# A change to a kernel

A Trainium2 kernel in raw Bass. Each change is traced through the code before it is run; then its result is given, and at the end why.

## The inputs

From the reference program:

~~~python
D_MODEL = 2048
BATCH = 1
SEQ = 256
DEPTH = 1
CHUNK = 64
MIX_WIDTH = D_MODEL
CONV_CH = MIX_WIDTH // 2
SSM_CH = MIX_WIDTH - CONV_CH
CONV_WIDTH = 31
SSM_GROUP_WIDTH = 16
SSM_GROUPS = SSM_CH // SSM_GROUP_WIDTH
SSM_STATE = 64
IN_COLS = 2 * CONV_CH + 2 * SSM_CH
N_GROUPS = 4
EXPERTS_PER_GROUP = 8
TOP_K = 2
D_EXPERT = 512
EPS = 1e-6
kernel_name = 'hymba_conformer_s5_hmoe_trunk'
~~~

The reference program's inputs, by name, type and shape:

~~~text
x: float32 [1, 256, 2048]
c: float32 [1, 2048]
w_ada: float32 [1, 2048, 12288]
b_ada: float32 [1, 12288]
norm1_g: float32 [1, 2048]
w_in: float32 [1, 2048, 4096]
conv_w: float32 [1, 31, 1024]
conv_b: float32 [1, 1024]
conv_ln_g: float32 [1, 1024]
conv_ln_b: float32 [1, 1024]
ssm_a_re: float32 [1, 64, 64]
ssm_a_im: float32 [1, 64, 64]
ssm_b_re: float32 [1, 64, 64, 16]
ssm_b_im: float32 [1, 64, 64, 16]
ssm_c_re: float32 [1, 64, 16, 64]
ssm_c_im: float32 [1, 64, 16, 64]
ssm_d: float32 [1, 1024]
ssm_log_dt: float32 [1, 64]
out_norm_conv_g: float32 [1, 1024]
out_norm_ssm_g: float32 [1, 1024]
w_out: float32 [1, 2048, 2048]
norm2_g: float32 [1, 2048]
router_group_w: float32 [1, 2048, 4]
router_group_b: float32 [1, 4]
router_expert_w: float32 [1, 4, 2048, 8]
router_expert_b: float32 [1, 4, 8]
exp_w_gate: float32 [1, 4, 8, 2048, 512]
exp_w_up: float32 [1, 4, 8, 2048, 512]
exp_w_down: float32 [1, 4, 8, 512, 2048]
final_norm_g: float32 [2048]
~~~

## The kernel

This version passes the check below. Parts that the changes do not touch are left out, as marked.

~~~python
import math
from contextlib import ExitStack
import concourse.bass as bass
from concourse import mybir
ALU = mybir.AluOpType
ACT = mybir.ActivationFunctionType
AX = mybir.AxisListType
F32 = mybir.dt.float32
I32 = mybir.dt.int32
U32 = mybir.dt.uint32
P = 128
D = 2048
T = 256
TT = T // P
KD = D // P
CH = 1024
CT_ = CH // P
TAPS = 31
PAD = TAPS - 1
G, HG, S = 64, 16, 64
PAIRS = G // 2
QUADS = PAIRS // 4
HALF = T // 2
NG, NE, F = 4, 8, 512
EXP = NG * NE
SLOTS = 64
HALF_SLOTS = SLOTS // TT
BE = 4
NB = EXP // BE
JOBS = (T // SLOTS) * NB
N = 512
EPS = 1e-6
# ... lines 33 to 38 left out
RING = 12
UNIT = 2048
# ... lines 41 to 76 left out
RING_PAIRS = RING // 2
assert len(JOB_LOADS) == D_UNITS // 2 and len(JOB_LOADS) % RING_PAIRS == 0
STEPS = [(pr, stage, u) for pr in range(2) for stage in range(2) for u in range(4)]
def trunk(nc, a, out):
    ctx = ExitStack()
    with ctx:
        def sb(name, shape, dt=F32):
            return ctx.enter_context(nc.sbuf_tensor(name, shape, dt))
        def sem(name):
            return ctx.enter_context(nc.semaphore(name))
        ring = sb("ring", [P, RING, UNIT])
        KB = 256
        arena = sb("arena", [P, 122 * KB])
        def at(kb, words, parts=P):
            o = int(kb * KB)
            return arena[0:parts, o:o + words]
# ... lines 93 to 95 left out
        uT = at(48, 8 * KB).rearrange("p (c t) -> p c t", c=CT_)
# ... lines 97 to 110 left out
        bdiag = at(114, 8 * KB).rearrange("p (c r g h) -> p c r g h", c=2, r=PAIRS, g=2)
        conv = at(16, 8 * KB).rearrange("p (c t) -> p c t", c=CT_)
        sq = at(56, 8 * KB).rearrange("p (c t) -> p c t", c=CT_)
# ... lines 114 to 120 stand in the diff
        gtmp = at(90, 4 * KB).rearrange("p (b n) -> p b n", b=2)
        xT = at(16, 16 * KB).rearrange("p (k t) -> p k t", k=KD)
        x1p = at(32, 16 * KB).rearrange("p (t k q) -> p t k q", t=TT, k=KD)
        acc = x1
# ... lines 125 to 128 left out
        onehot = at(63, KB)
        pick = at(62, KB)
# ... lines 131 to 137 left out
        ident = sb("ident", [P, P])
        iota = sb("iota", [P, SLOTS])
# ... lines 140 to 143 left out
        mod = sb("mod", [P, 6, KD])
# ... lines 145 to 147 left out
        ss = sb("ss", [P, 8])
        rstd = sb("rstd", [P, 4])
# ... lines 150 to 161 left out
        steps = at(62, HALF)
        place = [int(94 * KB)]
        def small(shape, dt_=F32, parts=P):
            words = math.prod(shape)
            v = arena[0:parts, place[0]:place[0] + words]
            place[0] += words
            if dt_ != F32:
                v = v.bitcast(dt_)
            if len(shape) == 2:
                v = v.rearrange("p (a b) -> p a b", a=shape[0])
            if len(shape) == 3:
                v = v.rearrange("p (a b c) -> p a b c", a=shape[0], b=shape[1])
# ... lines 174 to 180 stand in the diff
        place = [int(92 * KB)]
        lg = small([TT, NG + EXP])
        gp = small([TT, 8])
        top = small([TT, 8])
        topi = small([TT, 8], U32)
        etop = small([TT, 8])
        etopi = small([TT, 8], U32)
        rt = small([TT, 16])
        rank = small([TT, EXP])
        rankc = small([TT, BE])
        counts = small([EXP])
# ... lines 192 to 194 left out
        wr = at(118, KD * (NG + EXP)).rearrange("p (k e) -> p k e", k=KD)
# ... lines 196 to 199 left out
        lbias = at(121.75, NG + EXP)
# ... lines 201 to 207 left out
        ps = ctx.enter_context(nc.psum_tensor("ps", [P, 8, N], F32))
# ... lines 209 to 211 left out
        consumed = sem("units_consumed")
# ... lines 213 to 225 left out
        vec_order = sem("vector_order")
# ... lines 227 to 254 left out
        ada_copied = sem("ada_part_copied")
# ... lines 256 to 266 left out
        rbias_landed = sem("router_bias_landed")
# ... lines 268 to 293 left out
        out_done = sem("out_chunk_done")
        x1_ready = sem("x1_chunk_ready")
        x1_squares = sem("x1_squares")
        n2_var = sem("norm2_variance")
        n2_root = sem("norm2_root")
        n2_rstd = sem("norm2_rstd")
# ... lines 300 to 303 left out
        x1_turned = sem("x1_turned")
        x1_kept = sem("x1_transposes_stored")
        x1_last_kept = sem("x1_last_transposes_stored")
        x1_permuted = sem("x1_permuted")
# ... lines 308 to 310 left out
        logits_done = sem("logits_done")
        logits_biased = sem("logits_biased")
        logits_turned = sem("logits_turned")
# ... lines 314 to 319 stand in the diff
        pick_order = sem("picks_order")
        picks_ready = sem("picks_ready")
        wpicks_ready = sem("weighted_picks_ready")
        gathered = sem("tokens_gathered")
        tok_even = sem("tokens_even_stored")
        tok_odd = sem("tokens_odd_stored")
# ... lines 326 to 358 left out
        C_ORDER = [(n, q) for n in range(3) for q in (0, 1)] + [(n, q) for n in range(3) for q in (2, 3)] \
            + [(3, q) for q in range(4)]
        C_LIST = []
# ... lines 362 to 366 left out
        C_BASE = A_UNITS + B_UNITS
        OUT_AT = [C_BASE + C_LIST.index(("out", m)) for m in range(16)]
# ... lines 369 to 372 left out
        OUT_BANKS = [(0, 1), (4, 5), (2, 3), (0, 1)]
# ... lines 374 to 378 left out
        def load_pair(load, first=False):
# ... lines 380 to 395 left out
        def load_count(load, first=False):
# ... lines 397 to 401 left out
        def _(sp):
# ... lines 403 to 435 left out
            for x, (kind, m) in enumerate(C_LIST):
# ... lines 437 to 440 left out
                c, q = C_ORDER[m]
                if m == 8:
                    sp.wait_ge(side_done, QUADS)
                    sp.dma_start(x1, a["x"][0].rearrange("(t p) d -> p t d", p=P)).then_inc(x_again, 16)
                    sp.wait_ge(parts_ready, 3)
                    for i, part in enumerate((4, 3)):
                        sp.dma_start(col(ab_dram[i]), mod[:, part, :]).then_inc(ab_stored, 16)
                if m == 9:
                    sp.wait_ge(ab_stored, 32)
                    sp.wait_ge(z_ready, 2)
# ... lines 451 to 458 stand in the diff
                        src = (w_gate, w_up)[stage][2 * pr + x, :, u * UNIT:(u + 1) * UNIT]
                        sp.dma_start(ring[:, 2 * m + x, :], src).then_inc(landed[2 * m + x], 16)
            def halved_load():
# ... lines 462 to 468 stand in the diff
                    src = (w_gate, w_up)[stage][2 * pr + x, :, u * UNIT:(u + 1) * UNIT]
                    sp.dma_start(EXTRA_HALVES[half], src).then_inc(extra_landed[HALVED - RING_PAIRS], 16)
            def job_loads(j, e0, loads, first=False):
                for load in loads:
                    stage, pr, u2, x = JOB_LOADS[load]
                    e = e0 + (2 * pr + x)
                    if first and load < HALVED:
                        signal = extra_landed[load - RING_PAIRS]
# ... lines 477 to 483 stand in the diff
                    elif first and load == AGAIN:
                        signal = extra_landed[1]
                        sp.wait_ge(consumed, CONSUMED + 2 * (RING_PAIRS + 2))
                    elif first and load < AGAIN + 1 + RING_PAIRS:
                        signal = landed[2 * load_pair(load)]
                        sp.wait_ge(consumed, units_gone(load - RING_PAIRS - 1))
                    else:
                        signal = landed[2 * load_pair(load)]
                        sp.wait_ge(consumed, j * D_UNITS + units_gone(load - RING_PAIRS))
                    if stage < 2:
                        w = (w_gate, w_up)[stage]
                        src = w[bass.ds(e, 1), :, u2 * 2 * UNIT:(u2 + 1) * 2 * UNIT].rearrange("e p n -> (e p) n")
                    else:
                        src = w_down[bass.ds(e, 1), u2 * 2 * P:(u2 + 1) * 2 * P, :].rearrange("e (p i) n -> (e p) (i n)", i=2)
                    sp.dma_start(load_place(load, first), src).then_inc(signal, 16)
            def last_units(j, e0):
                for q in LAST_GROUPS:
                    sp.wait_ge(consumed, j * D_UNITS + units_gone(2 * q + 1 - RING_PAIRS))
                    for half in range(2):
                        for load in (2 * q, 2 * q + 1):
                            stage, pr, u2, x = JOB_LOADS[load]
                            e = e0 + (2 * pr + x)
                            src = w_down[bass.ds(e, 1), u2 * 2 * P:(u2 + 1) * 2 * P, :].rearrange("e (p i) n -> i (e p) n", i=2)
# ... lines 507 to 514 stand in the diff
            job_loads(0, 0, DOWN, True)
            job_loads(1, BE, HIDDEN)
            with sp.Fori(1, NB - 1) as j:
                job_loads(j, j * BE, DOWN)
                job_loads(j + 1, j * BE + BE, HIDDEN)
            sp.wait_ge(jobs_ready, 1)
            j_last = sp.value_load(job_last[0:1, 0:1], min_val=NB - 1, max_val=JOBS - 1)
            with sp.If(j_last > NB - 1):
                with sp.Fori(NB - 1, j_last) as j:
                    e0 = sp.value_load(jobi[0:1, bass.ds(j, 1)], min_val=0, max_val=EXP - BE)
# ... lines 525 to 537 left out
        def _(pe):
            mm = nc.tensor.matmul
            def tr(dst, src, k):
                return nc.tensor.transpose(dst, src, ident[0:k, 0:k])
            def arrived(n):
                pe.wait_ge(landed[n % RING], 16 * (n // RING + 1))
                return n % RING
# ... lines 545 to 777 left out
            def out_units(ms):
                for m in ms:
                    c, q = C_ORDER[m]
                    s = arrived(OUT_AT[m])
                    src, k0 = (uT, 4 * q - 8) if q >= 2 else (conv, 4 * q)
                    if m == 0:
                        pe.wait_ge(chunk_stored, 16)
                        pe.wait_ge(ada_copied, 11)
                        pe.wait_ge(yc_ready, CT_)
                    if m == 2:
                        pe.wait_ge(drive_read, QUADS)
                    if m == 4:
                        pe.wait_ge(side_stored, QUADS)
                        pe.wait_ge(sum_kept, 3)
                    if m == 6:
# ... lines 793 to 800 stand in the diff
                                      ring[:, s, kk * N:(kk + 1) * N], start=first, stop=end, skip_group_check=True)
# ... lines 802 to 829 stand in the diff
            channel_sum(3)
            out_units([4, 5, 6, 7])
            pe.wait_ge(ab_landed, 16)
            tr(ps[:, 6, 0:2 * KD], ab_rows, 2 * KD).then_inc(ab_turned, 1)
            out_units([8, 9])
# ... lines 835 to 841 stand in the diff
            mm(ps[:, 5, 0:NG + EXP], ones, wrbs, start=True, stop=True).then_inc(lbias_done, 1)
            logits(0)
            logits(1)
            s = arrived(GATE2_AT[KD - 1])
            pe.wait_ge(rolled, KD)
            pe.wait_ge(x1_ready, 6)
            for j in range(4):
# ... lines 849 to 867 stand in the diff
                chosen = pick.rearrange("p (r t x s) -> p r t x s", r=2, t=TT, x=2)
                for k in (2 * i, 2 * i + 1):
                    if k >= 2:
                        pe.wait_ge((tok_even, tok_odd)[k % 2], j * 8 + k // 2)
                    for t in range(TT):
                        for x in range(2):
                            half = slice(64 * x, 64 * x + 64)
                            dst = ps[half, 6 + k % 2, 0:T].rearrange("p (r x t s) -> p r x t s", r=2, x=2, t=TT)
                            last = mm(dst[:, :, :, t, :], x1p[:, t, k, half], chosen[:, :, t, :, :], start=True, stop=True,
                                      skip_group_check=True)
                            if t == 1:
                                last.then_inc(gathered, 1)
            def weights(j, m, first=False):
# ... lines 881 to 883 left out
                elif m % 2 == 0:
                    for load in (m, m + 1):
                        if first and load < HALVED:
                            pe.wait_ge(extra_landed[load - RING_PAIRS], 16)
                        elif first and load == HALVED:
                            pe.wait_ge(extra_landed[load - RING_PAIRS], 32)
                        elif first and load == AGAIN:
                            pe.wait_ge(extra_landed[1], 32)
                        else:
                            pe.wait_ge(landed[2 * load_pair(load, first)], j * 64 + load_count(load, first))
            def last_halves(m):
                for load in (m - 1, m):
# ... lines 896 to 901 stand in the diff
                if pr == 1 and u == 0:
                    if stage == 0:
# ... lines 904 to 906 left out
                weights(j, i, first)
                for kk in range(4):
                    for x in range(2):
                        unit = job_unit(i, x, first)
                        k = 4 * u + kk
# ... lines 912 to 915 left out
                        if kk == 3:
                            last.then_inc(consumed, 1)
# ... lines 918 to 964 left out
            def job(j):
# ... lines 966 to 971 left out
                for i in range(16):
                    gate_up(j + 1, i)
                    if i == 0:
                        pe.wait_ge(down_stored, j * 8 + 8)
                        pe.wait_ge(tok_even, j * 8 + 16)
                        pe.wait_ge(tok_odd, j * 8 + 16)
                    if i < 8 and i % 2 == 0:
                        combine(j, i // 2)
                    if i == 8:
                        turn_hidden(j + 1, 0)
# ... lines 982 to 994 stand in the diff
                if i == 9:
                    turn_picks(0)
# ... lines 997 to 1015 left out
        def _(act):
# ... lines 1017 to 1177 left out
            for g in range(STEPS_B):
# ... lines 1179 to 1185 left out
                if g == 25:
                    act.wait_ge(parts_ready, 1)
                    act.dma_start(col(gate_dram[0]), mod[:, 2, :]).then_inc(gate_stored, 16)
            side(86)
            act.wait_ge(gate_stored, 16)
            act.dma_start(gate1, gate_dram[0:1, :].to_broadcast([P, D])).then_inc(gate_landed, 16)
            act.wait_ge(gated, 1)
            A(sq, uT, ACT.Square).then_inc(squares, 1)
            act.wait_ge(sums, 4)
            act.wait_ge(scaled, 1)
            A(stat[:, 1, :], ps[:, 7, 0:T], ACT.Sqrt, bias=eps[:, :]).then_inc(sum_kept, 1)
            def turned(n, h):
# ... lines 1198 to 1215 stand in the diff
            permute_x1(0)
            square_x1(1)
            permute_x1(1)
            for c in range(3):
                for h in range(2):
                    turned(c, h)
                if c == 0:
# ... lines 1223 to 1241 stand in the diff
                  bias=mod[:, 3, k:k + 1]).then_inc(tok_odd, 1)
            def gate_silus(j, pr):
                act.wait_ge(gate_done, j * 2 + pr + 1)
                A(silu, ps[:, 0, :], ACT.Silu).then_inc(gate_silu, 1)
            def store_hidden(j, pr):
                act.wait_ge(hidden_turned, j * 2 + pr + 1)
                nc.scalar.copy(hidT[pr].rearrange("p j s -> p (j s)"), ps[:, 2 - 2 * pr, :]).then_inc(hidden_stored, 1)
            def job(j):
                store_hidden(j, 1)
                for k in range(1, KD, 2):
                    odd_tokens(j + 1, k)
                gate_silus(j + 1, 0)
# ... lines 1254 to 1260 stand in the diff
            act.dma_start(gate2, gate_dram[1:2, :].to_broadcast([P, D])).then_inc(gate2_landed, 16)
            store_hidden(0, 0)
            gate_silus(0, 1)
            act.wait_ge(consumed, CONSUMED + RING + 3)
            act.dma_start(fgain, a["final_norm_g"].rearrange("(o d) -> o d", o=1).to_broadcast([P, D])).then_inc(gain_landed, 16)
# ... lines 1266 to 1287 left out
        def _(pool):
            gp_ = nc.gpsimd
            n = [0]
            def link(ins):
                n[0] += 1
                ins.then_inc(pool_order, 1)
                pool.wait_ge(pool_order, n[0])
# ... lines 1295 to 1336 left out
            columns(1)
            diagonal(6)
            columns(2)
# ... lines 1340 to 1345 stand in the diff
            pool.wait_ge(counts_ready, 1)
            rounds = JOBS // NB
            most, flag, pos, e0, r0 = (jb[:, i, :] for i in range(5))
# ... lines 1349 to 1351 left out
            for r in range(rounds):
                rb = slice(r * NB, (r + 1) * NB)
                if r:
                    link(gp_.tensor_scalar(over, counts, float(r * HALF_SLOTS), None, ALU.is_gt))
# ... lines 1356 to 1385 left out
        def _(dve):
            V = nc.vector
            n = [0]
            def link(ins):
                n[0] += 1
                ins.then_inc(vec_order, 1)
                dve.wait_ge(vec_order, n[0])
# ... lines 1393 to 1604 left out
            for c in range(CT_):
                V.scalar_tensor_tensor(uT[:, c, :], uT[:, c, :], vT[:, 3, c:c + 1], stat[:, 1, :], ALU.mult,
                                       ALU.mult).then_inc(ys_ready, 1)
            def roll(first, last):
                for i in range(first, last):
                    n, unit = GATE2_AT[i], ring[:, GATE2_AT[i] % RING, :]
                    dve.wait_ge(landed[n % RING], 16 * (n // RING + 1))
                    if i == 0:
                        V.tensor_scalar(unit, unit, ccol[:, 0:1], None, ALU.mult).then_inc(rolled, 1)
                    else:
# ... lines 1615 to 1626 stand in the diff
            V.tensor_copy(ab, ps[:, 6, 0:2 * KD]).then_inc(ab_kept, 1)
            dve.wait_ge(ab_kept, 1)
# ... lines 1629 to 1631 left out
            residual(0)
            roll(6, 10)
            residual(1)
            dve.wait_ge(wr_ready, 1)
            scale, shift = (ab[:, i * KD:(i + 1) * KD].unsqueeze(2).to_broadcast([P, KD, NG + EXP]) for i in range(2))
            link(V.tensor_tensor(wrb, wr, shift, ALU.mult))
            link(V.tensor_reduce(wrbs, wrb.rearrange("p k e -> p e k"), AX.X, ALU.add))
            V.tensor_tensor(wr, wr, scale, ALU.mult).then_inc(weights_ready, 1)
# ... lines 1640 to 1710 stand in the diff
            def picks(j, e0, first_rank):
                block = rank[:, :, bass.ds(e0, BE)].rearrange("p t (r x) -> p r t x", r=2)
                if first_rank is None:
                    V.tensor_copy(by_pair, block).then_inc(pick_order, 1)
# ... lines 1715 to 1726 stand in the diff
                V.tensor_tensor(slots(wpick), slots(onehot), ranks.unsqueeze(2).to_broadcast(each),
                                ALU.mult).then_inc(wpicks_ready, 1)
                dve.wait_ge(wpicks_ready, j + 1)
            def even_tokens(j, i):
                k = 2 * i
                dve.wait_ge(gathered, j * 2 * KD + 2 * k + 2)
                V.tensor_scalar(xT[:, k, :], ps[:, 6, 0:T], mod[:, 4, k:k + 1],
                                mod[:, 3, k:k + 1], ALU.mult, ALU.add).then_inc(tok_even, 1)
# ... lines 1735 to 1762 left out
            def listed_picks(j):
                e0 = dve.value_load(jobi[0:1, bass.ds(j, 1)], min_val=0, max_val=EXP - BE)
                dve.wait_ge(tok_odd, j * 8)
                picks(j, e0, jobtab[:, 1, bass.ds(j, 1)])
# ... lines 1767 to 1775 stand in the diff
            hidden(0, 1)
            dve.wait_ge(gate2_landed, 16)
            with dve.Fori(0, NB - 2) as j:
                job(j, lambda: counted_picks(j + 2))
            def first_listed():
                dve.wait_ge(jobs_ready, 1)
                e0 = dve.value_load(jobi[0:1, NB:NB + 1], min_val=0, max_val=EXP - BE)
                dve.wait_ge(tok_odd, NB * 8)
                picks(NB, e0, jobtab[:, 1, NB:NB + 1])
# ... lines 1785 to 1828 left out
~~~

## The check

Each version is built for the chip and then run in the instruction-level simulator with its race detector on. The run must end, and the outputs must be finite and agree with the reference within bounds. A version can fail by a data race, a semaphore race, a deadlock, NaN or inf, wrong values, a read of memory that it has not written, or a refusal by the build. The simulator fills memory that was never written with NaN and refuses most reads of bytes that still belong to an earlier tile. The race detector takes semaphore waits and drains, with what follows from them, as order. Queue order serves between TensorE's matmuls and transposes, except in the row-tile case below; on another engine it does not order a compute instruction's write after an earlier compute instruction's read, whatever the distance. It also counts as data races, when nothing orders them, two engines on one PSUM bank and 32-partition quadrant, reads included; two matmuls from different row tiles of one tiling mode into one bank and quadrant; and two Pool instructions in which different Q7 cores both read or both write the same 16 partitions, the cores being counted from each operand's start partition. A wait on an engine's compute instruction covers its earlier compute instructions. Most reads of SBUF or PSUM bytes last written under another tensor's name are refused, padding included.

## Change 1, to the kernel above

~~~diff
--- before.py
+++ after.py
@@ -114,7 +114,7 @@
         stat = at(114, 2 * T).rearrange("p (n t) -> p n t", n=2)
         mean_w = at(116, P)
         csum = at(117, T)
-        x1sq = at(24, N)
+        x1sq = at(56, N)
         x1T = at(0, 16 * KB).rearrange("p (k t) -> p k t", k=KD)
         x1 = at(66, 16 * KB).rearrange("p (t d) -> p t d", t=TT)
         gate1 = at(82, 8 * KB)
@@ -174,7 +174,8 @@
             return v
         before = small([P])
         ones = small([P])
-        lgT = small([T], parts=NG + EXP)
+        lgT = small([T], parts=P)
+        fold = small([NG + EXP])
         sel = small([TT, 3, EXP])
         comb = small([TT, EXP])
         assert place[0] <= 98 * KB
@@ -314,6 +315,9 @@
         exp_in = sem("router_exp_in")
         exp_done = sem("router_exp_done")
         sel_ready = sem("selection_ready")
+        first_picks = sem("first_token_tile_picks_ready")
+        ahead = sem("first_token_tile_gathered")
+        ahead_kept = sem("first_token_tile_stored")
         rank_done = sem("rank_done")
         counts_ready = sem("counts_ready")
         jobs_ready = sem("jobs_ready")
@@ -451,8 +455,8 @@
                     sp.dma_start(ab_rows, ab_dram.rearrange("i (k p) -> (i k) p", p=P)).then_inc(ab_landed, 16)
                 start(n, ring[:, n % RING, :].rearrange("p (k n) -> p k n", k=4),
                       w_out[:, 4 * q:4 * q + 4, c * N:(c + 1) * N])
-            def first_units():
-                for m in range(RING_PAIRS):
+            def first_units(steps):
+                for m in steps:
                     pr, stage, u = STEPS[m]
                     for x in range(2):
                         slot_free(D_BASE + 2 * m + x)
@@ -462,7 +466,7 @@
                 stage, pr, u2, x = JOB_LOADS[HALVED]
                 for half in range(2):
                     if half == 0:
-                        sp.wait_ge(out_done, 4)
+                        sp.wait_ge(out_done, 5)
                     else:
                         sp.wait_ge(x1_ready, 2 * 4)
                     u = 2 * u2 + half
@@ -477,7 +481,7 @@
                         if load == RING_PAIRS:
                             sp.wait_ge(side_done, QUADS)
                         else:
-                            sp.wait_ge(logits_done, 1)
+                            sp.wait_ge(logits_done, 2)
                     elif first and load < AGAIN:
                         signal = landed[2 * load_pair(load, first)]
                         sp.wait_ge(consumed, CONSUMED + 2 * (load - HALVED - 1) + 2)
@@ -507,8 +511,9 @@
                             slot = 2 * load_pair(load) + half
                             sp.dma_start(ring[:, slot, :], src[half]).then_inc(landed[slot], 16)
             HIDDEN, DOWN = range(0, 16), range(16, 24)
-            first_units()
+            first_units(range(3))
             job_loads(0, 0, [RING_PAIRS], True)
+            first_units(range(3, RING_PAIRS))
             halved_load()
             job_loads(0, 0, [RING_PAIRS + 1], True)
             job_loads(0, 0, HIDDEN[HALVED + 1:], True)
@@ -793,8 +798,6 @@
                         pe.wait_ge(ys_ready, CT_)
                     for kk in range(4):
                         for t in range(TT):
-                            if m == 12 and kk == 0:
-                                pe.wait_ge(x1_ready, t + 1)
                             first = q == 0 and kk == 0
                             end = q == 3 and kk == 3
                             last = mm(ps[:, OUT_BANKS[c][t], :], src[:, k0 + kk, t * P:(t + 1) * P],
@@ -802,28 +805,67 @@
                     last.then_inc(consumed, 1)
                     if q == 3:
                         pe.drain().then_inc(out_done, 1)
-            def turn_x1(n):
-                for t in range(TT):
+            def last_chunk(t, ms, between):
+                for m in ms:
+                    c, q = C_ORDER[m]
+                    s = arrived(OUT_AT[m])
+                    src, k0 = (uT, 4 * q - 8) if q >= 2 else (conv, 4 * q)
+                    if m == 12:
+                        pe.wait_ge(x1_ready, t + 1)
+                    for kk in range(4):
+                        between(m, kk)
+                        last = mm(ps[:, OUT_BANKS[c][t], :], src[:, k0 + kk, t * P:(t + 1) * P],
+                                  ring[:, s, kk * N:(kk + 1) * N], start=(q == 0 and kk == 0), stop=(q == 3 and kk == 3))
+                    if t == 1:
+                        last.then_inc(consumed, 1)
+                    if q == 3:
+                        pe.drain().then_inc(out_done, 1)
+            def turn_x1(n, tiles=range(TT)):
+                for t in tiles:
                     pe.wait_ge(x1_ready, 2 * n + t + 1)
                     for h in range(2):
-                        if n:
+                        if n and t == 0:
                             pe.wait_ge(x1_kept, 2 * n + h - 1)
-                        else:
+                        elif n == 0:
                             pe.wait_ge(ab_kept, 1)
                         for i in range(2):
                             k = 4 * n + 2 * h + i
                             last = tr(ps[:, 6 + h, i * T + t * P:i * T + (t + 1) * P], x1[:, t, k * P:(k + 1) * P], P)
-                        if t == 1:
+                        if t == 1 or n == 3:
                             last.then_inc(x1_turned, 1)
-            def logits(n):
+            def logits(n, tiles=slice(0, T)):
                 for k in range(4 * n, 4 * n + 4):
-                    if k < 14:
+                    if n < 3:
                         pe.wait_ge(x1_kept, k // 2 + 1)
-                    else:
-                        pe.wait_ge(x1_last_kept, 1)
-                    last = mm(ps[0:NG + EXP, 4, 0:T], wr[:, k, :], x1T[:, k, :], start=(k == 0), stop=(k == KD - 1),
+                    odd = 64 * (k % 2)
+                    last = mm(ps[odd:odd + NG + EXP, 4, tiles], wr[:, k, :], x1T[:, k, tiles], start=(k < 2), stop=(k >= KD - 2),
                               skip_group_check=True)
                 return last
+            def last_logits(t):
+                pe.wait_ge(x1_kept, 6 + t + 1)
+                pe.wait_ge(x1_last_kept, t + 1)
+                logits(3, slice(t * P, (t + 1) * P)).then_inc(logits_done, 1)
+            def turn_logits(t):
+                pe.wait_ge(logits_biased, 2 * t + 2)
+                mm(ps[:, 5, 64 + 64 * t:64 + 64 * t + NG + EXP], lgT[:, t * P:(t + 1) * P], fold, start=True,
+                   stop=True).then_inc(logits_turned, 1)
+            def rank_tokens(t):
+                pe.wait_ge(sel_ready, t + 1)
+                mm(ps[:, 5, 192 + 32 * t:224 + 32 * t], before, sel[:, t, 2, :], start=True, stop=True).then_inc(rank_done, 1)
+            def gather_ahead(k):
+                if k == 0:
+                    pe.wait_ge(first_picks, 1)
+                    pe.wait_ge(x1_permuted, 7)
+                    pe.wait_ge(x1_ready, 7)
+                    pe.wait_ge(ada_copied, 12)
+                if k >= 3:
+                    pe.wait_ge(ahead_kept, k - 2)
+                bank = (0, 2, 3)[k % 3]
+                chosen = pick.rearrange("p (r t x s) -> p r t x s", r=2, t=TT, x=2)
+                for x in range(2):
+                    half = slice(64 * x, 64 * x + 64)
+                    mm(ps[half, bank, 0:P].rearrange("p (r x s) -> p r x s", r=2, x=2), x1p[:, 0, k, half], chosen[:, :, 0, :, :],
+                       start=True, stop=True, skip_group_check=True).then_inc(ahead, 1)
             out_units([0, 1, 2])
             side(86)
             out_units([3])
@@ -835,7 +877,7 @@
             turn_x1(0)
             out_units([10, 11])
             turn_x1(1)
-            out_units([12, 13])
+            last_chunk(0, (12, 13), lambda m, kk: None)
             turn_x1(2)
             pe.wait_ge(weights_ready, 1)
             pe.wait_ge(token_consts, 1)
@@ -849,19 +891,46 @@
                 last = mm(ps[32 * j:32 * j + 32, 3, :], ones[:, 0:32], ring[:, s, j * N:(j + 1) * N], start=True, stop=True)
             last.then_inc(gate2_summed, 1)
             pe.drain().then_inc(ada_done, 1)
-            out_units([14, 15])
-            logits(2)
-            turn_x1(3)
-            logits(3).then_inc(logits_done, 1)
-            pe.wait_ge(logits_biased, 1)
-            for t in range(TT):
-                last = tr(ps[:, 1, t * 64:t * 64 + NG + EXP], lgT[:, t * P:(t + 1) * P], NG + EXP)
-            last.then_inc(logits_turned, 1)
-            pe.wait_ge(sel_ready, 1)
-            mm(ps[:, 2, 0:EXP], before, sel[:, 0, 2, :], start=True, stop=True)
-            mm(ps[:, 2, EXP:2 * EXP], before, sel[:, 1, 2, :], start=True, stop=True)
-            mm(ps[:, 2, 2 * EXP:3 * EXP], ones, sel[:, 0, 2, :], start=True, stop=True)
-            mm(ps[:, 2, 3 * EXP:4 * EXP], ones, sel[:, 1, 2, :], start=True, stop=True).then_inc(rank_done, 1)
+            last_chunk(0, (14, 15), lambda m, kk: None)
+            def first_tile(m, kk):
+                if (m, kk) == (12, 1):
+                    logits(2)
+                if (m, kk) == (12, 2):
+                    turn_x1(3, [0])
+                if (m, kk) == (13, 0):
+                    last_logits(0)
+                if (m, kk) == (13, 2):
+                    turn_logits(0)
+                if (m, kk) == (15, 1):
+                    rank_tokens(0)
+            last_chunk(1, range(12, 16), first_tile)
+            for k in range(2):
+                gather_ahead(k)
+            turn_x1(3, [1])
+            gather_ahead(2)
+            last_logits(1)
+            turn_logits(1)
+            for k in range(3, 11):
+                gather_ahead(k)
+            rank_tokens(1)
+            for k in range(11, KD):
+                gather_ahead(k)
+            mm(ps[:, 4, 0:EXP], ones, sel[:, 0, 2, :], start=True, stop=True)
+            mm(ps[:, 4, EXP:2 * EXP], ones, sel[:, 1, 2, :], start=True, stop=True).then_inc(rank_done, 1)
+            def gather_rest(i):
+                if i == 0:
+                    pe.wait_ge(picks_ready, 1)
+                    pe.wait_ge(x1_permuted, 8)
+                    pe.wait_ge(x1_last_kept, 2)
+                    pe.wait_ge(x1_kept, 8)
+                chosen = pick.rearrange("p (r t x s) -> p r t x s", r=2, t=TT, x=2)
+                for k in (2 * i, 2 * i + 1):
+                    if k >= 2:
+                        pe.wait_ge((tok_even, tok_odd)[k % 2], k // 2)
+                    for x in range(2):
+                        half = slice(64 * x, 64 * x + 64)
+                        mm(ps[half, 6 + k % 2, 0:P].rearrange("p (r x s) -> p r x s", r=2, x=2), x1p[:, 1, k, half],
+                           chosen[:, :, 1, :, :], start=True, stop=True, skip_group_check=True).then_inc(gathered, 1)
             def gather(j, i):
                 if i == 0:
                     pe.wait_ge(picks_ready, j + 1)
@@ -896,6 +965,8 @@
                     pe.wait_ge(landed[2 * load_pair(load) + 1], 16 * (ROUNDS + 2))
             def gate_up(j, i, first=False):
                 pr, stage, u = STEPS[i]
+                if first and i == 0:
+                    pe.wait_ge(ahead_kept, KD)
                 if pr == 0 and stage == 0:
                     pe.wait_ge(tok_even, j * 8 + 2 * u + 2)
                     pe.wait_ge(tok_odd, j * 8 + 2 * u + 2)
@@ -982,13 +1053,12 @@
                     if i == 9:
                         pe.wait_ge(added, j * 8 + 8)
                         turn_picks(j + 1)
-            pe.wait_ge(x1_permuted, 8)
-            gather(0, 0)
-            gather(0, 1)
+            gather_rest(0)
+            gather_rest(1)
             for i in range(16):
                 if i < 3:
-                    gather(0, 2 * i + 2)
-                    gather(0, 2 * i + 3)
+                    gather_rest(2 * i + 2)
+                    gather_rest(2 * i + 3)
                 gate_up(0, i, True)
                 if i == 8:
                     turn_hidden(0, 0)
@@ -1198,18 +1268,18 @@
                 act.wait_ge(x1_turned, 2 * n + h + 1)
                 nc.scalar.copy(x1T[:, 4 * n + 2 * h:4 * n + 2 * h + 2, :].rearrange("p k t -> p (k t)"),
                                ps[:, 6 + h, :]).then_inc(x1_kept, 1)
-            def square_x1(c):
-                for t in range(TT):
+            def square_x1(c, tiles=range(TT)):
+                for t in tiles:
                     n = 2 * c + t
                     act.wait_ge(x1_ready, n + 1)
                     if n:
                         act.wait_ge(x1_squares, n)
                     A(x1sq, x1[:, t, c * N:(c + 1) * N], ACT.Square,
                       accum_out=ss[:, t * 4 + c:t * 4 + c + 1]).then_inc(x1_squares, 1)
-            def permute_x1(c):
+            def permute_x1(c, tiles=range(TT)):
                 if c == 0:
                     act.wait_ge(sums, 4)
-                for t in range(TT):
+                for t in tiles:
                     nc.scalar.copy(x1p[:, t, :, 32 * c:32 * c + 32],
                                    x1[:, t, c * N:(c + 1) * N].rearrange("p (q k) -> p k q", k=KD)).then_inc(x1_permuted, 1)
             square_x1(0)
@@ -1223,19 +1293,47 @@
                     square_x1(2)
                     permute_x1(2)
             ada_copy(3)
-            square_x1(3)
-            turned(3, 0)
-            act.wait_ge(n2_var, 1)
-            A(rstd[:, 2:4], rstd[:, 0:2], ACT.Sqrt).then_inc(n2_root, 1)
-            permute_x1(3)
+            def turned_tile(t):
+                act.wait_ge(x1_turned, 6 + 2 * t + 1)
+                nc.scalar.copy(x1T[:, 12:14, t * P:(t + 1) * P],
+                               ps[:, 6, :].rearrange("p (k t) -> p k t", k=2)[:, :, t * P:(t + 1) * P]).then_inc(x1_kept, 1)
+            def root_x1(t):
+                act.wait_ge(n2_var, t + 1)
+                A(rstd[:, 2 + t:3 + t], rstd[:, t:t + 1], ACT.Sqrt).then_inc(n2_root, 1)
+            def keep_logits(t):
+                act.wait_ge(logits_done, t + 1)
+                for odd in range(2):
+                    rows = slice(64 * odd, 64 * odd + NG + EXP)
+                    nc.scalar.copy(lgT[rows, t * P:(t + 1) * P], ps[rows, 4, t * P:(t + 1) * P]).then_inc(logits_biased, 1)
+            def keep_ahead(k):
+                act.wait_ge(ahead, 2 * k + 2)
+                A(xT[:, k, :].rearrange("p (n t s) -> p n t s", n=BE, t=TT)[:, :, 0, :],
+                  ps[:, (0, 2, 3)[k % 3], 0:P].rearrange("p (n s) -> p n s", n=BE), ACT.Identity, scale=mod[:, 4, k:k + 1],
+                  bias=mod[:, 3, k:k + 1]).then_inc(ahead_kept, 1)
+            square_x1(3, [0])
+            turned_tile(0)
+            root_x1(0)
+            keep_logits(0)
+            permute_x1(3, [0])
+            keep_ahead(0)
+            keep_ahead(1)
+            square_x1(3, [1])
+            turned_tile(1)
+            root_x1(1)
+            keep_ahead(2)
+            keep_logits(1)
+            for k in range(3, 6):
+                keep_ahead(k)
+            permute_x1(3, [1])
+            for k in range(6, KD):
+                keep_ahead(k)
             act.wait_ge(parts_ready, 4)
             act.dma_start(col(gate_dram[1]), mod[:, 5, :]).then_inc(gate_stored, 16)
-            act.wait_ge(logits_done, 1)
-            nc.scalar.copy(lgT[:, :], ps[0:NG + EXP, 4, 0:T]).then_inc(logits_biased, 1)
-            act.wait_ge(exp_in, 1)
-            A(rt[:, :, 0:4], rt[:, :, 0:4], ACT.Exp).then_inc(exp_done, 1)
-            act.wait_ge(exp_in, 2)
-            A(rt[:, :, 6:7], rt[:, :, 5:6], ACT.Exp).then_inc(exp_done, 1)
+            def router_exps():
+                act.wait_ge(exp_in, 1)
+                A(rt[:, :, 0:4], rt[:, :, 0:4], ACT.Exp).then_inc(exp_done, 1)
+                act.wait_ge(exp_in, 2)
+                A(rt[:, :, 6:7], rt[:, :, 5:6], ACT.Exp).then_inc(exp_done, 1)
             def odd_tokens(j, k):
                 act.wait_ge(gathered, j * 2 * KD + 2 * k + 2)
                 A(xT[:, k, :], ps[:, 7, 0:T], ACT.Identity, scale=mod[:, 4, k:k + 1],
@@ -1254,7 +1352,11 @@
                 store_hidden(j + 1, 0)
                 gate_silus(j + 1, 1)
             for k in range(1, KD, 2):
-                odd_tokens(0, k)
+                act.wait_ge(gathered, 2 * k + 2)
+                A(xT[:, k, :].rearrange("p (n t s) -> p n t s", n=BE, t=TT)[:, :, 1, :],
+                  ps[:, 7, 0:P].rearrange("p (n s) -> p n s", n=BE), ACT.Identity, scale=mod[:, 4, k:k + 1],
+                  bias=mod[:, 3, k:k + 1]).then_inc(tok_odd, 1)
+            router_exps()
             gate_silus(0, 0)
             act.wait_ge(gate_stored, 32)
             act.wait_ge(consumed, CONSUMED + RING + 1)
@@ -1340,6 +1442,8 @@
             diagonal(7)
             pool.wait_ge(side_done, QUADS)
             link(gp_.memset(ones, 1.0))
+            link(gp_.memset(lgT, 0.0))
+            link(gp_.tensor_tensor(fold, ident[:, 0:NG + EXP], ident[:, 64:64 + NG + EXP], ALU.add))
             gp_.affine_select(out=before, in_=ones, compare_op=ALU.is_gt, fill=0.0, base=0,
                               pattern=[[1, P]], channel_multiplier=-1).then_inc(token_consts, 1)
             columns(3)
@@ -1615,12 +1719,13 @@
                         dve.wait_ge(rolled, i)
                         V.scalar_tensor_tensor(unit, unit, ccol[:, i:i + 1], ring[:, GATE2_AT[i - 1] % RING, :], ALU.mult,
                                                ALU.add).then_inc(rolled, 1)
-            def residual(c):
-                for t in range(TT):
-                    dve.wait_ge(out_done, c + 1)
-                    link(V.tensor_tensor(gtmp[:, t, :], ps[:, OUT_BANKS[c][t], :], gate1[:, c * N:(c + 1) * N], ALU.mult))
+            def residual(c, tiles=range(TT)):
+                for t in tiles:
+                    dve.wait_ge(out_done, c + 1 + (c == 3 and t == 1))
+                    product = gtmp[:, 0 if c == 3 else t, :]
+                    link(V.tensor_tensor(product, ps[:, OUT_BANKS[c][t], :], gate1[:, c * N:(c + 1) * N], ALU.mult))
                     cc = slice(c * N, (c + 1) * N)
-                    V.tensor_tensor(x1[:, t, cc], x1[:, t, cc], gtmp[:, t, :], ALU.add).then_inc(x1_ready, 1)
+                    V.tensor_tensor(x1[:, t, cc], x1[:, t, cc], product, ALU.add).then_inc(x1_ready, 1)
                     dve.wait_ge(x1_ready, 2 * c + t + 1)
             roll(0, 6)
             dve.wait_ge(ab_turned, 1)
@@ -1640,71 +1745,73 @@
             roll(10, 13)
             residual(2)
             roll(13, KD)
-            residual(3)
-            dve.wait_ge(x1_turned, 8)
-            V.tensor_copy(x1T[:, 14:16, :].rearrange("p k t -> p (k t)"), ps[:, 7, :]).then_inc(x1_last_kept, 1)
-            dve.wait_ge(x1_squares, 8)
-            link(V.tensor_reduce(rstd[:, 0:2], ss[:, :].rearrange("p (t c) -> p t c", t=TT), AX.X, ALU.add))
-            V.tensor_scalar(rstd[:, 0:2], rstd[:, 0:2], 1.0 / D, EPS, ALU.mult, ALU.add).then_inc(n2_var, 1)
-            dve.wait_ge(n2_root, 1)
-            V.reciprocal(rstd[:, 0:2], rstd[:, 2:4]).then_inc(n2_rstd, 1)
-            dve.wait_ge(n2_rstd, 1)
+            def turned_tile(t):
+                dve.wait_ge(x1_turned, 6 + 2 * t + 2)
+                V.tensor_copy(x1T[:, 14:16, t * P:(t + 1) * P],
+                              ps[:, 7, :].rearrange("p (k t) -> p k t", k=2)[:, :, t * P:(t + 1) * P]).then_inc(x1_last_kept, 1)
+            def norm_x1(t):
+                r = rstd[:, t:t + 1]
+                dve.wait_ge(x1_squares, 6 + t + 1)
+                link(V.tensor_reduce(r, ss[:, 4 * t:4 * t + 4], AX.X, ALU.add))
+                V.tensor_scalar(r, r, 1.0 / D, EPS, ALU.mult, ALU.add).then_inc(n2_var, 1)
+                dve.wait_ge(n2_root, t + 1)
+                V.reciprocal(r, rstd[:, 2 + t:3 + t]).then_inc(n2_rstd, 1)
+                dve.wait_ge(n2_rstd, t + 1)
+            def route(t):
+                r = rstd[:, t:t + 1]
+                turned = ps[:, 5, 64 + 64 * t:64 + 64 * t + NG + EXP]
+                dve.wait_ge(logits_turned, t + 1)
+                link(V.scalar_tensor_tensor(gp[:, t, 0:NG], turned[:, 0:NG], r, lbias[:, 0:NG], ALU.mult, ALU.add))
+                link(V.scalar_tensor_tensor(lg[:, t, NG:], turned[:, NG:], r, lbias[:, NG:], ALU.mult, ALU.add))
+                link(V.max(top[:, t, :], gp[:, t, :]))
+                link(V.max_index(topi[:, t, :], top[:, t, :], gp[:, t, :]))
+                gi = rt[:, t, 4:5]
+                link(V.tensor_copy(gi, topi[:, t, 0:1]))
+                group_hot = comb[:, t, 0:NG]
+                link(V.tensor_scalar(group_hot, iota[:, 0:NG], gi, None, ALU.is_equal))
+                masked = sel[:, t, 0, :].rearrange("p (e g) -> p e g", g=NG)
+                link(V.tensor_tensor(masked, lg[:, t, NG:].rearrange("p (g e) -> p e g", g=NG),
+                                     group_hot.unsqueeze(1).to_broadcast([P, NE, NG]), ALU.mult))
+                esel = rank[:, t, 0:NE]
+                link(V.tensor_reduce(esel, masked, AX.X, ALU.add))
+                link(V.max(etop[:, t, :], esel))
+                link(V.max_index(etopi[:, t, :], etop[:, t, :], esel))
+                two = rt[:, t, 8:10]
+                link(V.tensor_copy(two, etopi[:, t, 0:2]))
+                link(V.scalar_tensor_tensor(two, gi.to_broadcast([P, 2]), float(NE), two, ALU.mult, ALU.add))
+                for i in range(2):
+                    link(V.tensor_scalar(sel[:, t, i, :], iota[:, 0:EXP], rt[:, t, 8 + i:9 + i], None, ALU.is_equal))
+                V.tensor_tensor(sel[:, t, 2, :], sel[:, t, 0, :], sel[:, t, 1, :], ALU.add).then_inc(sel_ready, 1)
+            ranks = rankc.rearrange("p t e -> p (t e)")
+            by_pair = ranks.rearrange("p (r t x) -> p r t x", r=2, t=TT)
+            ordinal = iota[:, 1:1 + HALF_SLOTS]
+            def by_tile(v, t):
+                return v.rearrange("p (r t x s) -> p r t x s", r=2, t=TT, x=2)[:, :, t, :, :]
+            def first_tile_picks(t, done):
+                dve.wait_ge(rank_done, t + 1)
+                dve.wait_ge(sel_ready, t + 1)
+                found = ps[:, 5, 192 + 32 * t:224 + 32 * t]
+                link(V.scalar_tensor_tensor(by_pair[:, :, t, :], found[:, 0:BE].rearrange("p (r x) -> p r x", r=2), 1.0,
+                                            sel[:, t, 2, 0:BE].rearrange("p (r x) -> p r x", r=2), ALU.add, ALU.mult))
+                link(V.tensor_tensor(by_tile(onehot, t), ordinal.unsqueeze(1).unsqueeze(1).to_broadcast([P, 2, 2, HALF_SLOTS]),
+                                     by_pair[:, :, t, :].unsqueeze(3).to_broadcast([P, 2, 2, HALF_SLOTS]), ALU.is_equal))
+                V.tensor_scalar(by_tile(pick, t), by_tile(onehot, t), rstd[:, t:t + 1], None, ALU.mult).then_inc(done, 1)
+                link(V.scalar_tensor_tensor(rank[:, t, :], found, 1.0, sel[:, t, 2, :], ALU.add, ALU.mult))
             dve.wait_ge(lbias_done, 1)
             dve.wait_ge(rbias_landed, 32)
             link(V.tensor_tensor(lbias, ps[:, 5, 0:NG + EXP], rbias, ALU.add))
             link(V.memset(gp[:, :, :], -3.0e38))
-            dve.wait_ge(logits_turned, 1)
-            for t in range(TT):
-                link(V.scalar_tensor_tensor(lg[:, t, :], ps[:, 1, t * 64:t * 64 + NG + EXP], rstd[:, t:t + 1], lbias,
-                                            ALU.mult, ALU.add))
-            link(V.tensor_copy(gp[:, :, 0:NG], lg[:, :, 0:NG]))
-            for t in range(TT):
-                link(V.max(top[:, t, :], gp[:, t, :]))
-                link(V.max_index(topi[:, t, :], top[:, t, :], gp[:, t, :]))
-            V.tensor_tensor(rt[:, :, 0:4], lg[:, :, 0:NG], top[:, :, 0:1].to_broadcast([P, TT, NG]),
-                            ALU.subtract).then_inc(exp_in, 1)
-            gi = rt[:, :, 4:5]
-            link(V.tensor_copy(gi, topi[:, :, 0:1]))
-            group_hot = comb[:, :, 0:NG]
-            link(V.tensor_tensor(group_hot, iota[:, 0:NG].unsqueeze(1).to_broadcast([P, TT, NG]),
-                                 gi.to_broadcast([P, TT, NG]), ALU.is_equal))
-            masked = sel[:, :, 0, :].rearrange("p t (e g) -> p t e g", g=NG)
-            link(V.tensor_tensor(masked, lg[:, :, NG:].rearrange("p t (g e) -> p t e g", g=NG),
-                                 group_hot.unsqueeze(2).to_broadcast([P, TT, NE, NG]), ALU.mult))
-            esel = rank[:, :, 0:NE]
-            link(V.tensor_reduce(esel, masked, AX.X, ALU.add))
-            for t in range(TT):
-                link(V.max(etop[:, t, :], esel[:, t, :]))
-                link(V.max_index(etopi[:, t, :], etop[:, t, :], esel[:, t, :]))
-            V.tensor_tensor(rt[:, :, 5:6], etop[:, :, 1:2], etop[:, :, 0:1], ALU.subtract).then_inc(exp_in, 1)
-            link(V.tensor_copy(rt[:, :, 8:10], etopi[:, :, 0:2]))
-            link(V.scalar_tensor_tensor(rt[:, :, 8:10], gi.to_broadcast([P, TT, 2]), float(NE), rt[:, :, 8:10],
-                                        ALU.mult, ALU.add))
-            io = iota[:, 0:EXP].unsqueeze(1).to_broadcast([P, TT, EXP])
-            for i in range(2):
-                link(V.tensor_tensor(sel[:, :, i, :], io, rt[:, :, 8 + i:9 + i].to_broadcast([P, TT, EXP]), ALU.is_equal))
-            V.tensor_tensor(sel[:, :, 2, :], sel[:, :, 0, :], sel[:, :, 1, :], ALU.add).then_inc(sel_ready, 1)
-            dve.wait_ge(exp_done, 2)
-            link(V.tensor_reduce(rt[:, :, 10:11], rt[:, :, 0:4], AX.X, ALU.add))
-            link(V.tensor_scalar(rt[:, :, 11:12], rt[:, :, 6:7], 1.0, None, ALU.add))
-            link(V.tensor_tensor(rt[:, :, 10:11], rt[:, :, 10:11], rt[:, :, 11:12], ALU.mult))
-            link(V.reciprocal(rt[:, :, 12:13], rt[:, :, 10:11]))
-            link(V.tensor_tensor(rt[:, :, 13:14], rt[:, :, 12:13], rt[:, :, 6:7], ALU.mult))
-            dve.wait_ge(sel_ready, 1)
-            for i in range(2):
-                link(V.tensor_tensor(sel[:, :, i, :], sel[:, :, i, :], rt[:, :, 12 + i:13 + i].to_broadcast([P, TT, EXP]),
-                                     ALU.mult))
-            link(V.tensor_tensor(comb[:, :, :], sel[:, :, 0, :], sel[:, :, 1, :], ALU.add))
-            dve.wait_ge(rank_done, 1)
-            link(V.scalar_tensor_tensor(rank[:, :, :], ps[:, 2, 0:2 * EXP].rearrange("p (t e) -> p t e", t=TT), 1.0,
-                                        sel[:, :, 2, :], ALU.add, ALU.mult))
-            link(V.tensor_scalar(rank[:, :, :], rank[:, :, :], 1.0, None, ALU.subtract))
-            V.tensor_reduce(counts, ps[:, 2, 2 * EXP:4 * EXP].rearrange("p (t e) -> p e t", t=TT), AX.X,
-                            ALU.max).then_inc(counts_ready, 1)
-            dve.wait_ge(counts_ready, 1)
+            residual(3, [0])
+            turned_tile(0)
+            norm_x1(0)
+            route(0)
+            first_tile_picks(0, first_picks)
+            residual(3, [1])
+            turned_tile(1)
+            norm_x1(1)
+            route(1)
+            first_tile_picks(1, picks_ready)
             PICK_STEPS = 3
-            ranks = rankc.rearrange("p t e -> p (t e)")
-            by_pair = ranks.rearrange("p (r t x) -> p r t x", r=2, t=TT)
             each = [P, TT * BE, HALF_SLOTS]
             def slots(v):
                 return v.rearrange("p (n s) -> p n s", s=HALF_SLOTS)
@@ -1715,12 +1822,14 @@
                 else:
                     V.tensor_scalar(by_pair, block, first_rank, None, ALU.subtract).then_inc(pick_order, 1)
                 dve.wait_ge(pick_order, j * PICK_STEPS + 1)
-                V.tensor_tensor(slots(onehot), iota[:, 0:HALF_SLOTS].unsqueeze(1).to_broadcast(each),
+                V.tensor_tensor(slots(onehot), ordinal.unsqueeze(1).to_broadcast(each),
                                 ranks.unsqueeze(2).to_broadcast(each), ALU.is_equal).then_inc(pick_order, 1)
                 dve.wait_ge(pick_order, j * PICK_STEPS + 2)
                 V.tensor_tensor(pick.rearrange("p (r t q) -> p r t q", r=2, t=TT), onehot.rearrange("p (r t q) -> p r t q", r=2, t=TT),
                                 rstd[:, 0:2].unsqueeze(1).unsqueeze(3).to_broadcast([P, 2, TT, SLOTS]),
                                 ALU.mult).then_inc(picks_ready, 1)
+                weighted_picks(j, e0)
+            def weighted_picks(j, e0):
                 weights = comb[:, :, bass.ds(e0, BE)].rearrange("p t (r x) -> p r t x", r=2)
                 V.tensor_copy(by_pair, weights).then_inc(pick_order, 1)
                 dve.wait_ge(pick_order, j * PICK_STEPS + 3)
@@ -1767,9 +1876,34 @@
             def counted_picks(j):
                 dve.wait_ge(tok_odd, j * 8)
                 picks(j, j * BE, None)
-            picks(0, 0, None)
+            def router_weights():
+                dve.wait_ge(exp_done, 2)
+                link(V.tensor_reduce(rt[:, :, 10:11], rt[:, :, 0:4], AX.X, ALU.add))
+                link(V.tensor_scalar(rt[:, :, 11:12], rt[:, :, 6:7], 1.0, None, ALU.add))
+                link(V.tensor_tensor(rt[:, :, 10:11], rt[:, :, 10:11], rt[:, :, 11:12], ALU.mult))
+                link(V.reciprocal(rt[:, :, 12:13], rt[:, :, 10:11]))
+                link(V.tensor_tensor(rt[:, :, 13:14], rt[:, :, 12:13], rt[:, :, 6:7], ALU.mult))
+                for i in range(2):
+                    V.tensor_tensor(sel[:, :, i, :], sel[:, :, i, :], rt[:, :, 12 + i:13 + i].to_broadcast([P, TT, EXP]),
+                                    ALU.mult).then_inc(pick_order, 1)
+                dve.wait_ge(pick_order, 2)
+                link(V.tensor_tensor(comb[:, :, :], sel[:, :, 0, :], sel[:, :, 1, :], ALU.add))
             for i in range(8):
-                even_tokens(0, i)
+                k = 2 * i
+                dve.wait_ge(gathered, 2 * k + 2)
+                V.tensor_scalar(xT[:, k, :].rearrange("p (n t s) -> p n t s", n=BE, t=TT)[:, :, 1, :],
+                                ps[:, 6, 0:P].rearrange("p (n s) -> p n s", n=BE), mod[:, 4, k:k + 1],
+                                mod[:, 3, k:k + 1], ALU.mult, ALU.add).then_inc(tok_even, 1)
+                if i == 1:
+                    V.tensor_tensor(rt[:, :, 0:4], gp[:, :, 0:NG], top[:, :, 0:1].to_broadcast([P, TT, NG]),
+                                    ALU.subtract).then_inc(exp_in, 1)
+                    V.tensor_tensor(rt[:, :, 5:6], etop[:, :, 1:2], etop[:, :, 0:1], ALU.subtract).then_inc(exp_in, 1)
+                    dve.wait_ge(rank_done, 3)
+                    V.tensor_reduce(counts, ps[:, 4, 0:2 * EXP].rearrange("p (t e) -> p e t", t=TT), AX.X,
+                                    ALU.max).then_inc(counts_ready, 1)
+                    dve.wait_ge(counts_ready, 1)
+            router_weights()
+            weighted_picks(0, 0)
             hidden(0, 0)
             store_picks(0)
             counted_picks(1)
~~~

### Trace

1. Hunks, in order.
- `x1sq` moves from `at(24)` to `at(56)`.
- `lgT` widens to 128 partitions, and `fold` (36 words) is added.
- Semaphores `first_picks`, `ahead`, `ahead_kept` are added.
- SP: `first_units` is split, the halved load waits `out_done` 5, and the x1T-sized extra load waits `logits_done` 2.
- PE: `last_chunk` handles output chunk 3 per token tile (banks 0, 1). `turn_x1`, `logits` and the rank matmuls go per tile, `gather_ahead` uses banks 0/2/3, and `gather_rest` uses 6/7.
- ACT: per-tile `turned_tile`, `root_x1`, `keep_logits` (`lgT`) and `keep_ahead` (`xT`); the exps come later.
- Pool: `lgT` memset and `fold`.
- DVE: `residual` per tile, `route(t)`, `first_tile_picks`, 1-based ranks, and `router_weights` after the tokens.

2. Space. From 94 KB: 128+128+256+36+192+64 = 804 words against 1024, so the assert holds. `lgT` keeps its 256 words. The second `small` block starts at 92 KB, which is `gtmp[:, 1]` (gtmp is 90..94). Does `memset(gp)`, now before `residual(3)`, get overwritten? `product = gtmp[:, 0 if c == 3 else t, :]` keeps chunk 3 in 90..92, and `residual(2)` has already waited on `x1_ready` 6. Closed.

3. `x1sq` at 56..58 lies on `sq` (56..64). DVE's reads of `sq` end before `sums` 4, which ACT awaits before `square_x1`. The move is needed: 24 is inside `xT` (16..32), now filled early. `keep_ahead(0)` writes 16..17, which is `conv`. It waits `ahead` 2, issued after `last_chunk(1, ...)`, so the conv reads are finished. Other tenants of 56..62 and 24..32 are in omitted lines.

4. `out_done`: chunks 0..2 give 3, tile 0 of chunk 3 gives 4, tile 1 gives 5. `dve.wait_ge(out_done, c + 1 + (c == 3 and t == 1))` asks 4, then 5. Bank 0 is started after `x1_ready` 1 and bank 1 after `x1_ready` 2, the chunk-0 reads. `last_chunk` drops `skip_group_check`, but each bank's group runs from q=0, kk=0 to q=3, kk=3 with nothing else in that bank.

5. Ring. Units 12..15 now stay held until the tile-1 pass, where `consumed` rises in the same order 12, 13, 14, 15. Can a gate2 load or unit 14/15 wait on unit 12's slot? That needs 12 or more C units behind unit 12. The construction of `C_LIST` is left out. The roll calls (13 units rolled before `residual(2)`, 3 after) suggest about three outs and a few gate2 units behind it, under 12. Not provable, but no printed line shows a cycle.

6. `x1_turned`: 2, 4, 6 for n=0..2, then 7, 8 (tile 0) and 9, 10 (tile 1). ACT waits 7 and 9, DVE 8 and 10. `x1_kept`: 6 from `turned`, then 7, 8. `turn_x1(3,[1])` skips the `x1_kept` wait: can it hit bank 6 or 7 while tile 0 is read? `last_logits(0)` earlier on PE waited `x1_kept` 7 and `x1_last_kept` 1, which covers both reads. Closed.

7. Logits. Even k writes rows 0..35, odd k rows 64..99. k=0 clears quadrants 0-1 and k=1 clears 2-3; the Trainium skill's PSUM page gives the zero region as bank × quadrants written, so neither start disturbs the other. k=2..15 accumulate, `logits(3)` by column slice. ACT reads tile 0 of bank 4 in `keep_logits(0)`. The next PE write there, `last_logits(1)`, waits `x1_kept` 8, a later ACT instruction. Closed.

8. `lgT` rows 36..63 and 100..127 are Pool zeros. PE awaits `token_consts`, whose instruction follows the memset and `fold`, and ACT's writes follow `logits_done`. `fold[p,j]` is 1 at p=j and p=64+j, so `turn_logits` sums both halves. Pool's operands are SBUF, and each instruction is linked before the next.

9. Bank 5. lbias is in 0..35, turned logits at 64 and 128, ranks at 192 and 224. DVE's lbias read precedes `x1_last_kept` 1, which leads to `logits_done` 1 and `turn_logits(0)`. `rank_tokens(0)` waits `sel_ready` 1, after the `route(0)` reads. `turn_logits(1)` depends on `x1_last_kept` 2, after `first_tile_picks(0)` fully reads its ranks. `rank_tokens(1)` waits `sel_ready` 2. New starts clear bits, not data. Closed.

10. `gather_ahead`: k=0 waits `x1_permuted` 7 (three chunks of two, then tile 0 of chunk 3), `first_picks`, `x1_ready` 7 (bank 0 read) and `ada_copied` 12 (bank 3). k=3 returns to bank 0 with `ahead_kept` 1, k=15 with 13. `ahead` reaches 2k+2. `keep_ahead` writes slot halves t=0. The first `gate_up` waits `ahead_kept` 16 before bank 0 and `xT`.

11. Progress through tile 1. PE issues `gather_ahead` 0, 1, then the turns, and `gather_ahead(2)` before `last_logits(1)`. ACT does keep 0, 1, square, turned, `root_x1(1)` (`n2_var` 2 from DVE, which needs `x1_squares` 8 and `x1_turned` 10, both already reachable), keep 2, `keep_logits(1)`. Then `gather_ahead` 3..10 meet keeps 3..5, `permute_x1(3,[1])` and keeps 6 on. No cycle.

12. Does writing pick's t=1 slots race with PE reading t=0? The view `(r t x s)` separates them in 64-word blocks, so the bytes are disjoint. Likewise `xT` tiles: 32-word slots.

13. `gather_rest` waits `picks_ready` 1, `x1_permuted` 8, `x1_kept` 8 and `x1_last_kept` 2. `gathered` rises by 2 per k, 32 in all, matching `j * 2 * KD` later. `tok_even` and `tok_odd` end at 8. `rank` for tile 1 is read from bank 5 after `picks_ready`, yet later PE work passes `tok_even`, a subsequent DVE instruction.

14. Ranks are now 1-based, 0 for unselected; `ordinal = iota[:, 1:33]` matches 1..32. A listed job subtracting 32 maps 33..64 to 1..32. `by_pair[:, :, t, :]` has the same r, x order as `picks`.

15. `route`: `gp[:, t, 0:NG]` holds group logits; `lg[:, :, 0:NG]` is unwritten, and its old readers now use `gp`. `etop`, `top` and `rt` columns survive until the exps.

16. `pick_order`: `router_weights` gives 2, `weighted_picks(0,0)` gives 3, then waits 0*3+3. Job 1 waits 4. Consistent.

17. DVE at i==1 waits `rank_done` 3: two rank matmuls plus the counts matmul, all before `gather_rest(0)`. The counts read of bank 4 follows `keep_logits(1)`. Bank 0 is the printed gate bank, while the up bank is omitted. ACT exps come after the odd tokens and need `exp_in` from i==1; DVE's `exp_done` wait comes after its eight tokens. No cycle.

18. SP: 48..56 frees at `out_done` 5 if half 0 replaces `uT`, and x1T frees at `logits_done` 2. The placements are omitted, but the raised counts match the last reads.

19. Weighing. No printed line yields a fault. The riskiest new access is `turn_x1(3,[1])` into banks 6/7 without its own wait, closed by `pe.wait_ge(x1_kept, 6 + t + 1)` and `pe.wait_ge(x1_last_kept, t + 1)` in `last_logits(0)`. Remaining doubt lies in the omitted placements and `C_LIST`. The forecast is a pass.

Verdict before the run: it passes the check (chance of passing: 77 in 100).

### Result

The version passed the check. It also gave the right result on a Trainium2 chip.

## Why change 1 passed

A near version failed with a data race:

~~~text
PsumBankConflict: PSUM bank conflict (core 0): PE WRITE(ps) and the earlier DVE READ(ps) both use PSUM bank 5, partitions 0-31, and nothing orders them: the earlier instruction is DVE instruction #624 and engine PE is only synchronized with DVE instructions through #622.
Prior Instruction I-5635 : DVE TensorTensor wait:S[router_bias_landed]>=32 out=[dt.float32@arena_set+31168:[[31232, 128], [1, 36]]] in=[dt.float32@ps_set+2560:[[4096, 128], [1, 36]], dt.float32@arena_set+30848:[[31232, 128], [1, 36]]] op=AluOpType.add  update:S[vector_order]++1
[cut]
~~~

From that version to this one (the hunks that bear on the fault; 7 others are left out):

~~~diff
--- before.py
+++ after.py
@@ -846,10 +847,7 @@
                 logits(3, slice(t * P, (t + 1) * P)).then_inc(logits_done, 1)
             def turn_logits(t):
-                pe.wait_ge(logits_biased, t + 1)
-                for odd in range(2):
-                    rows = slice(64 * odd, 64 * odd + NG + EXP)
-                    last = mm(ps[:, 5, 64 + 64 * t:64 + 64 * t + NG + EXP], lgT[rows, t * P:(t + 1) * P], ident[rows, rows],
-                              start=(odd == 0), stop=(odd == 1), skip_group_check=True)
-                last.then_inc(logits_turned, 1)
+                pe.wait_ge(logits_biased, 2 * t + 2)
+                mm(ps[:, 5, 64 + 64 * t:64 + 64 * t + NG + EXP], lgT[:, t * P:(t + 1) * P], fold, start=True,
+                   stop=True).then_inc(logits_turned, 1)
             def rank_tokens(t):
                 pe.wait_ge(sel_ready, t + 1)
@@ -1722,7 +1723,8 @@
                 for t in tiles:
                     dve.wait_ge(out_done, c + 1 + (c == 3 and t == 1))
-                    link(V.tensor_tensor(gtmp[:, t, :], ps[:, OUT_BANKS[c][t], :], gate1[:, c * N:(c + 1) * N], ALU.mult))
+                    product = gtmp[:, 0 if c == 3 else t, :]
+                    link(V.tensor_tensor(product, ps[:, OUT_BANKS[c][t], :], gate1[:, c * N:(c + 1) * N], ALU.mult))
                     cc = slice(c * N, (c + 1) * N)
-                    V.tensor_tensor(x1[:, t, cc], x1[:, t, cc], gtmp[:, t, :], ALU.add).then_inc(x1_ready, 1)
+                    V.tensor_tensor(x1[:, t, cc], x1[:, t, cc], product, ALU.add).then_inc(x1_ready, 1)
                     dve.wait_ge(x1_ready, 2 * c + t + 1)
             roll(0, 6)
@@ -1796,11 +1798,11 @@
                 V.tensor_scalar(by_tile(pick, t), by_tile(onehot, t), rstd[:, t:t + 1], None, ALU.mult).then_inc(done, 1)
                 link(V.scalar_tensor_tensor(rank[:, t, :], found, 1.0, sel[:, t, 2, :], ALU.add, ALU.mult))
-            residual(3, [0])
-            turned_tile(0)
-            norm_x1(0)
             dve.wait_ge(lbias_done, 1)
             dve.wait_ge(rbias_landed, 32)
             link(V.tensor_tensor(lbias, ps[:, 5, 0:NG + EXP], rbias, ALU.add))
             link(V.memset(gp[:, :, :], -3.0e38))
+            residual(3, [0])
+            turned_tile(0)
+            norm_x1(0)
             route(0)
             first_tile_picks(0, first_picks)
~~~

The easiest place to break is PSUM bank 5, which holds the bias product in columns 0 to 35, then the folded logits, then the ranks. PE's `turn_logits(0)` writes it while DVE may still read the bias. The line `link(V.tensor_tensor(lbias, ps[:, 5, 0:NG + EXP], rbias, ALU.add))` now stands before `residual(3, [0])`. It therefore precedes DVE's `x1_last_kept` 1, for which `last_logits(0)` waits; `logits_done`, ACT's `keep_logits(0)` and `logits_biased` then lead to `turn_logits(0)`.

In the near version the same read came after `norm_x1(0)`. The last DVE point that PE inherits is likely `n2_var`, through ACT's `root_x1(0)` before `keep_logits(0)`. That fits the message: read #624, synchronized through #622. The PE write is likely `turn_logits(0)`; the message does not name it. The rule, one bank and quadrant even at disjoint columns, is in the check and in the Trainium skill's PSUM page.

The old kernel read the bias late too, but it turned logits into bank 1 and ranked into bank 2.

The early memset of `gp` is safe because `product = gtmp[:, 0 if c == 3 else t, :]` spares the 92 KB area. The near version's `gtmp[:, 1]` in chunk 3 would have overwritten tile 0's router values (not run).

The trace in hindsight. The forecast was right. Step 9 decided it: it placed the lbias read before `x1_last_kept` 1 and followed that to `turn_logits(0)`. Step 2 closed the scratch overlap with the chunk-3 `product` line. Recounted: 804 words; `x1_turned` 10; `gathered` 32; `pick_order` 3, then 4. One reason is false: step 3 calls the move of `x1sq` needed because 24 lies inside `xT`. The old place, 24..26, is `xT` k = 8 and 9. ACT's last square, `square_x1(3, [1])`, comes before `turned_tile(1)`, whose `x1_kept` 8 `last_logits(1)` awaits before PE issues `gather_ahead(8)`, so `keep_ahead(8)` is already ordered after it. That overlap does not require the move. Step 19 named banks 6/7 as riskiest; the near run points to bank 5, which step 9 had closed. Step 5 rested on the unseen `C_LIST`, step 18 on unseen placements, and step 14's subtraction of 32 on the unseen job table. The result settles these doubts for this schedule, as far as these inputs take the paths in question: no cycle in the ring, no race reported on the early loads, and right values.

To carry over. When work on one token tile is moved ahead into a PSUM bank that still holds another result, find the last read of that bank by the other engine and check that it comes before the increment from which the writer's wait chain starts. Disjoint columns do not help.
